# A change to a kernel

A Trainium2 kernel in raw Bass. Each change is traced through the code before it is run; then its result is given, and at the end why.

## The inputs

From the reference program:

~~~python
D_MODEL = 1024
BATCH = 1
SEQ = 1024
DEPTH = 1
N_MIXERS = 3
RMS_EPS = 1e-6
BLOCK = 128
NEG = -1e30
SWA_HEAD_DIM = 64
SWA_HEADS = D_MODEL // SWA_HEAD_DIM
SWA_KV_HEADS = SWA_HEADS // 8
SWA_GROUP = SWA_HEADS // SWA_KV_HEADS
WINDOW = 128
SB_HEAD_DIM = 64
SB_HEADS = D_MODEL // SB_HEAD_DIM
RET_QK_DIM = 256
RET_HEADS = D_MODEL // RET_QK_DIM
RET_V_DIM = 2 * RET_QK_DIM
D_FF = 4 * D_MODEL
N_A = len(range(0, DEPTH, N_MIXERS))
N_B = len(range(1, DEPTH, N_MIXERS))
N_C = len(range(2, DEPTH, N_MIXERS))
GRID_W = 64
CTX_LEN = 256
MLA_HEADS = 8
QK_NOPE = 64
QK_ROPE = 32
QK_DIM = QK_NOPE + QK_ROPE
V_DIM = 64
Q_LORA = 384
KV_LORA = 256
ROPE_THETA = 10000.0
Q_BLOCK = 128
F_GROUPS = 4
F_GROUP_DIM = 128
D_F = F_GROUPS * F_GROUP_DIM
OFF_Q = 0
OFF_KV = OFF_Q + Q_LORA
OFF_KPE = OFF_KV + KV_LORA
OFF_F = OFF_KPE + QK_ROPE
OFF_GA = OFF_F + D_F
OFF_GB = OFF_GA + D_MODEL
N_IN = OFF_GB + D_MODEL
N_EXPERTS = 16
D_EXPERT = 512
CAPACITY_FACTOR = 2
EPS = 1e-6
def setup_inputs(seed=0):
    out = dict(first_inputs(seed))
    for name, value in second_inputs(seed + 1).items():
        if name != "x":
            out[name + "_2"] = value
    return out
def setup_inputs(seed=0):
    import zlib
    import numpy as np
    out = dict(_drawn_inputs(seed))
    spreads = {}
    factors = {'attn_norm': 5.4,
     'mlp_norm': 3.021,
     'final_norm': 2.885,
     'swa_sinks': 2.858,
     'ctx_2': 8.0,
     'c_ctx_2': 8.0,
     'b_mod_2': 4.457,
     'norm1_g_2': 8.0,
     'q_a_norm_g_2': 8.0,
     'kv_a_norm_g_2': 8.0,
     'w_q_up_2': 4.603,
     'q_norm_g_2': 8.0,
     'k_norm_g_2': 8.0,
     'norm2_g_2': 8.0}
    for name, (base, spread) in spreads.items():
        noise = np.random.default_rng([zlib.crc32(name.encode()), seed]).standard_normal(out[name].shape)
        drawn = base * np.exp(spread * noise) if base else spread * noise
        out[name] = __import__('jax').numpy.asarray(drawn.astype(out[name].dtype))
    for name, factor in factors.items():
        out[name] = (out[name] * factor).astype(out[name].dtype)
    return out
~~~

## The kernel

This version passes the check below. Parts that the changes do not touch are left out, as marked.

~~~python
from contextlib import ExitStack
import numpy as np
import concourse.bass as bass
from concourse import mybir
F32 = mybir.dt.float32
F32R = mybir.dt.float32r
U32 = mybir.dt.uint32
ALU = mybir.AluOpType
ACT = mybir.ActivationFunctionType
AX = mybir.AxisListType
P = 128
T = 1024
TC = 256
TA = T + TC
EPS = 1e-6
KB = 1024
MLA_SCALE = 96.0 ** -0.5
O_CONST = 0
O_RING = 7 * KB
N_RAW, N_HL = 3, 4
O_HL = O_RING + N_RAW * 4 * KB
O_X = O_HL + N_HL * 8 * KB
O_U = O_X + 32 * KB
O_V = O_U + 64 * KB
# ... lines 25 to 28 left out
    def wait_ge(self, sem, value):
        if self.met.get(id(sem), 0) < value:
            self.met[id(sem)] = value
            self.e.wait_ge(sem, value)
class Steps:
    def __init__(self, sem):
        self.sem, self.value, self.taken = sem, {}, 0
    def plan(self, *steps):
        for s in steps:
            assert s not in self.value, s
            self.value[s] = len(self.value) + 1
# ... lines 40 to 43 left out
    def one(self, *step):
        self.taken += 1
        assert self.value[step] == self.taken, (step, self.value[step], self.taken)
        return self.sem, 1
class Loads:
    def __init__(self, sem):
        self.sem = sem
    def at(self, n):
        return self.sem, 16 * n
class Stage:
    def __init__(self, sem, name, pool=True):
        self.pe, self.act, self.dve = (Steps(sem(f"{name}_{e}")) for e in ("products", "act", "dve"))
        self.pool = Steps(sem(f"{name}_pool")) if pool else None
# ... lines 57 to 60 left out
def f(ap):
    return ap.bitcast(F32)
def mm3(e, o, l, r, first, last, skip=False):
    e.matmul(o, l[0], r[0], start=first, stop=False, skip_group_check=skip)
    e.matmul(o, l[0], r[1], start=False, stop=False, skip_group_check=skip)
    return e.matmul(o, l[1], r[0], start=False, stop=last, skip_group_check=skip)
def _program(nc, A, out, ctx):
    def sem(name):
        return ctx.enter_context(nc.semaphore(name))
    base = (nc.sbuf_base + 31) // 32 * 32
    ctx.enter_context(nc.sbuf_tensor("arena", [P, ARENA // 4], F32))
    psum = ctx.enter_context(nc.psum_tensor("psum", [P, 8, 512], F32))
    def at(name, shape, off, dt=F32):
        return nc.alloc_sbuf_tensor_at(name, [P] + list(shape), dt, offset=base + off)
    def pair(name, shape, off_hi, off_lo):
        return at(name + "_hi", shape, off_hi, F32R), at(name + "_lo", shape, off_lo, F32R)
    def bank(b, lo=0, hi=512):
        return psum[:, b, lo:hi]
    def two(b, c0=0, c1=1024):
        return psum[:, b:b + 2, :].rearrange("p b n -> p (b n)")[:, c0:c1]
    def half(i):
        return slice(512 * i, 512 * i + 512)
    ident = at("ident", [128], O_CONST)
# ... lines 84 to 89 left out
    small = at("small", [128], O_CONST + 5120)
# ... lines 91 to 94 left out
    GQA, GKVA = vec[:, 40:43], vec[:, 43:45]
    BMOD = vec[:, 48:96]
    SINK = vec[:, 96:112]
    EPSV = vec[:, 112:113]
    INV1024, INV384, INV256 = vec[:, 113:114], vec[:, 114:115], vec[:, 115:116]
    INV_EPS, EPSEPS = vec[:, 117:119], vec[:, 119:120]
    GQD, GKD, GQK = vec[:, 124:125], vec[:, 125:126], vec[:, 126:127]
# ... lines 102 to 107 left out
    def next_banks(n=1, but=()):
        b = turn[0]
        while b + n > 8 or set(but) & set(range(b, b + n)):
            b = (b + 1) % 8
        turn[0] = (b + n) % 8
        return b
    emptied = {}
    def claim(pe, b, n=1):
        for i in range(b, b + n):
            for mark in emptied.pop(i, ()):
                pe.wait_ge(*mark)
    def hand_over(b, n, *marks):
        for i in range(b, b + n):
# ... lines 121 to 127 stand in the diff
    w_hl = [pair(f"w{i}", [1024], O_HL + i * 8 * KB, O_HL + i * 8 * KB + 4 * KB) for i in range(N_HL)]
    w_raw_free = [None] * N_RAW
    w_hi, w_lo = sem("w_hi_made"), sem("w_lo_made")
    def tile(name, i, done, width=1024):
# ... lines 132 to 142 left out
    def load_tile(sp, t):
        x = tiles[t]
        if x.raw_before is not None:
            sp.wait_ge(w_lo, x.raw_before + 1)
        for mark in (w_raw_free[x.slot] or ()) if x.load == 1 else ():
            sp.wait_ge(*mark)
# ... lines 149 to 154 stand in the diff
            act.wait_ge(*w_in[x.slot].at(x.load))
            if x.place_before is not None:
# ... lines 157 to 171 stand in the diff
        return w_hl[tiles[t].place]
    def cols(w, k, n):
        return w[0][:, k * n:(k + 1) * n], w[1][:, k * n:(k + 1) * n]
    def ch(t, k, c0=0, c1=1024):
        return t[0][:, k, c0:c1], t[1][:, k, c0:c1]
    class Norm:
        def __init__(self, name, sg, n, sq, inv, width=T, slot=0, but=(), scale=None, col=0):
# ... lines 179 to 184 left out
        def plan_banks(self, but=()):
            self.b = next_banks(self.banks, but)
        def buf(self, k):
            return self.sq[1 + k % (len(self.sq) - 1) if k else 0][:, 0:self.w]
        def square(self, act, k, x, *marks):
# ... lines 190 to 194 left out
            scale = 1.0 if self.scale is None else self.scale[:, k:k + 1]
            act.e.activation(self.buf(k), x, ACT.Square, scale=scale).then_inc(*self.s.act.one(self.name, "sq", k))
        def add(self, dve, k):
            dve.wait_ge(*self.s.act(self.name, "sq", k))
            if k > 1:
                dve.wait_ge(*self.s.dve(self.name, "add", k - 1))
            dve.e.tensor_tensor(self.buf(0), self.buf(0), self.buf(k), ALU.add).then_inc(
                *self.s.dve.one(self.name, "add", k))
# ... lines 203 to 211 left out
        def root(self, act, *marks):
            act.wait_ge(*self.s.pe(self.name, "sum"))
            for mark in marks:
                act.wait_ge(*mark)
            act.e.activation(st[:, self.slot, self.col], psum[:, self.b_sum, 0:self.nb], ACT.Sqrt,
                             bias=EPSV).then_inc(*self.s.act.one(self.name, "sd"))
# ... lines 218 to 245 left out
        def __init__(self, name, nm, gain, src, dst, n=8, shift=None):
# ... lines 247 to 258 left out
        def done(self, k):
            return (self.nm.s.pool if self.of_pool(k) else self.nm.s.dve)(self.name, "lo", k)
# ... lines 261 to 295 left out
        def on_pool(self, pool):
            for k in range(self.n):
                if self.of_pool(k):
                    self.lo(pool, k).then_inc(*self.nm.s.pool.one(self.name, "lo", k))
    class NormH(Norm):
        def __init__(self, name, sg, n, sq, inv, warm=None, **other):
# ... lines 302 to 338 left out
        def root(self, act, i):
            act.wait_ge(*self.s.pe(self.name, "sum", i))
            act.e.activation(st[:, self.slot, 4 * i:4 * i + 4], psum[:, self.b_sums[i], 0:4], ACT.Sqrt,
                             bias=EPSV).then_inc(*self.s.act.one(self.name, "sd", i))
# ... lines 343 to 349 left out
        def rows(self, pe, dg):
            claim(pe, self.b, 2)
            for i in range(2):
                pe.wait_ge(*self.s.dve(self.name, "dg", i))
                pe.e.matmul(bank(self.b + i), ones[:], dg[:, 4 * i:4 * i + 4, :].rearrange("p a b -> p (a b)"),
                            start=True, stop=True).then_inc(*self.s.pe.one(self.name, "row", i))
# ... lines 356 to 369 left out
        def done(self, k, i=1):
            return self.nm.s.dve(self.name, "lo", 0, i) if k == 0 else super().done(k)
# ... lines 372 to 412 left out
    X = at("X", [8, 1024], O_X)
    x_in = [Loads(sem(f"x_in{i}")) for i in range(4)]
    sq = [at(f"sq{i}", [1024], O_V + (48 + 4 * i) * KB) for i in range(3)]
    dg = at("dg", [8, P], O_V + 56 * KB)
    tmp = [at(f"tmp{i}", [1024], O_V + 4 * i * KB) for i in range(2)]
    U = pair("U", [8, 1024], O_U, O_U + 32 * KB)
# ... lines 419 to 439 left out
        for dst, src in ((ident, "ident"), (ones, "ones"), (vec, "vec"), (gq, "gq"), (gk, "gk"), (rope, "rope")):
# ... lines 441 to 498 left out
    B_T, B_O = vt_b, (kv_b[2], kv_b[3])
# ... lines 500 to 572 left out
        tiles[T_Q[j]].done = sw.pe("q", j, 1)
# ... lines 574 to 580 left out
        src = bank(B_T[i]).rearrange("p (n h d) -> p n h d", n=4, h=2)
# ... lines 582 to 587 left out
            pool.e.dma_start(bS[z][:], A["bias"][z]).then_inc(bias_in[z].sem, 16)
# ... lines 589 to 601 left out
                pool.e.dma_start(bS[(j + 3) % 2][:], A["bias"][j + 3]).then_inc(bias_in[(j + 3) % 2].sem, 16)
# ... lines 603 to 785 left out
                    dve.e.tensor_tensor(sink_e, sink_e, ssum(j), ALU.add).then_inc(*sw.dve.one("sum", j))
# ... lines 787 to 1028 left out
        tiles[T_UP[i]].done = ml.pe("up", i, 1)
# ... lines 1030 to 1048 left out
        who, i = mod_jobs[n]
# ... lines 1050 to 1107 left out
                    dve.e.tensor_tensor(lo, relu[h][:], f(hi), ALU.subtract).then_inc(*ml.dve.one("lo", i, h))
# ... lines 1109 to 1170 left out
    CSH1, CSC1 = mod[:, 48:56], mod[:, 56:64]
# ... lines 1172 to 1278 left out
    fo = Stage(sem, "fourier", pool=False)
# ... lines 1280 to 1325 left out
        def one(g):
            act.wait_ge(*fo.pe("e", g))
            act.e.activation(ex[:, 3 * g:3 * g + 3], psum[:, g_b[g] + 1, 0:3], ACT.Copy,
                             accum_out=y512[:, g:g + 1]).then_inc(*fo.act.one("e", g))
# ... lines 1330 to 1388 left out
            e.tensor_tensor(fo_[:, 1:512], a[:, 1:512], b[:, 511:0:-1], ALU.subtract).then_inc(*fo.dve.one("fo", g))
# ... lines 1390 to 1454 left out
    def four_pe(pe):
# ... lines 1456 to 1502 left out
        over_positions(1)
        over_channels(3)
# ... lines 1505 to 1511 stand in the diff
    gbs = [at(f"gb{i}", [1024], O_V + (40 + 4 * i) * KB) for i in range(2)]
    tsb = [at(f"tsb{i}", [1024], O_V + (48 + 4 * i) * KB) for i in range(2)]
    ctx_in = Loads(sem("ctx_in"))
    ts_out = [Loads(sem(f"ts_out{i}")) for i in range(2)]
    gb = Stage(sem, "gate_b", pool=False)
# ... lines 1517 to 1519 left out
    for j in range(8):
# ... lines 1521 to 1538 left out
        if j == 4:
            for k in range(8):
                gb.dve.plan(("ct", k))
                gb.act.plan(("ch", k))
# ... lines 1543 to 1548 stand in the diff
            pool.wait_ge(*gb.dve("fo", j, 1))
            pool.e.dma_start(A["ts"][j], tsb[j % 2][:]).then_inc(ts_out[j % 2].sem, 16)
    def gates_b_act(act):
        for j in range(8):
# ... lines 1553 to 1556 left out
            for i in range(2):
                act.wait_ge(*gb.pe("gb", j, i))
                if j > 1:
                    act.wait_ge(*gb.dve("fo", j - 2, i))
                act.e.activation(gbs[j % 2][:, half(i)], bank(gb_b[j, i]), ACT.Sigmoid).then_inc(
                    *gb.act.one("gb", j, i))
            if j == 2:
                nc_.root(act)
            make_hi(act, T_FO[j] + 3)
# ... lines 1566 to 1572 stand in the diff
            if j == 1:
                for k in range(1, 8):
                    nc_.add(dve, k)
            make_lo(dve, T_FO[j] + 3)
            for i in range(2):
                dve.wait_ge(*gb.pe("fo", j, i))
                dve.wait_ge(*gb.act("gb", j, i))
                if j > 1:
                    dve.wait_ge(*ts_out[j % 2].at(j // 2))
                dve.e.tensor_tensor(tsb[j % 2][:, half(i)], bank(fo_b[j, i]), gbs[j % 2][:, half(i)],
                                    ALU.mult).then_inc(*gb.dve.one("fo", j, i))
            if j == 2:
                nc_.diag(dve, cdg)
            if j == 4:
                dve.wait_ge(*gb.pe("nc", "row"))
                for k in range(8):
                    if k > 1:
                        dve.wait_ge(*gb.dve("cl", k - 2))
# ... lines 1591 to 1597 stand in the diff
            if j == 2:
                nc_.sums(pe)
# ... lines 1600 to 1603 left out
            for i in range(2):
# ... lines 1605 to 1608 left out
                m.then_inc(*gb.pe.one("gb", j, i))
                hand_over(b, 1, gb.act("gb", j, i))
            w = use(pe, T_FO[j])
            for i in range(2):
                b = fo_b[j, i]
                claim(pe, b)
                for g in range(4):
                    pe.wait_ge(*y_mark(g))
# ... lines 1617 to 1725 stand in the diff
        w = use(pe, T_GA[j])
        for i in range(2):
# ... lines 1728 to 1731 left out
            m.then_inc(*la.pe.one("ga", j, i))
            hand_over(b, 1, la.act("ga", j, i))
    def latent_pe(pe):
# ... lines 1735 to 1743 left out
        for k in range(2):
            w = use(pe, T_KVA[k])
            for i in range(3):
                b = la_b["k", k, i]
                claim(pe, b)
                for kc in range(8):
                    if i < 2:
# ... lines 1751 to 1848 stand in the diff
    q_b, k_b = {}, {}
    v_b = (7, 5)
# ... lines 1851 to 1858 left out
    for n in range(10):
        k_b[n] = next_banks()
# ... lines 1861 to 1878 stand in the diff
        hd.act.plan(("v", n))
        hd.dve.plan(("v", n))
    T_VUP = tile("w_vup", 0, hd.pe("v", 9))
# ... lines 1882 to 1885 left out
    def by_head(D, n, c0=0, c1=96):
        return D[:, n, :].rearrange("p (h d) -> p h d", h=8)[:, :, c0:c1]
# ... lines 1888 to 1909 stand in the diff
            for k in range(2):
# ... lines 1911 to 1917 stand in the diff
        if n > 1:
# ... lines 1919 to 1927 left out
    def v_copy(n, x):
        return vq[:, n, :, 1:3, :] if x else vq[:, n, :, 0:4:3, :], bank(v_b[n % 2]).rearrange(
            "p (c a d) -> p c a d", c=4, a=2)
    def heads_act(act):
        for i3 in range(3):
            make_hi(act, T_QUP[i3] + 3)
            for n2 in (1, 3):
                d, s = q_copy(i3, n2)
# ... lines 1936 to 1974 stand in the diff
            for n2 in (0, 2):
# ... lines 1976 to 1978 left out
        make_lo(dve, T_KUP + 3)
# ... lines 1980 to 2025 stand in the diff
        for s in range(2):
# ... lines 2027 to 2031 left out
        pool.e.tensor_tensor(D, D, rot[:].rearrange("p (n d) -> p n d", n=8), ALU.add).then_inc(
# ... lines 2033 to 2039 stand in the diff
        rotate(pool, kpe[:, 0:8, :], rope[:, :, 0:32], rope[:, :, 32:64], lambda x: (x + "k",))
# ... lines 2041 to 2045 left out
        for s in range(2):
            pool.e.tensor_tensor(sr[:, :, :, s, :], sr[:, :, :, s, :], gr[:, :, 1 - s, :].unsqueeze(1).to_broadcast(
# ... lines 2048 to 2054 stand in the diff
                   rope[:, n, 32:64].unsqueeze(1).to_broadcast([P, 8, 32]), lambda x: (x + "q", n))
    F_AO = (len(tiles) - T_Q[7] - 1) % N_HL
# ... lines 2057 to 2069 left out
    S = psum[:, 0:5, :].rearrange("p b n -> p (b n)")
# ... lines 2071 to 2075 left out
    def s_of(m, c0=0, c1=TA):
# ... lines 2077 to 2335 left out
    def attn_dve(dve):
        def turn_heads(who, h, i):
            D, nb, dst = heads_of(who)
            w = min(512, nb * P - 512 * i)
            hi, lo = (x[0:96, 512 * i:512 * i + w] for x in dst[h % 2])
# ... lines 2341 to 2348 stand in the diff
                m = dve.e.tensor_tensor(lo, src, f(hi), ALU.subtract)
            m.then_inc(*at_s.dve.one(who, h, i))
# ... lines 2351 to 2354 left out
        def part(m, i):
            dve.wait_ge(*at_s.pe("logits", m - 1 + i))
            dve.e.tensor_reduce(nmp[m // 2 % 2][:, i:i + 1], s_of(m, *((256, TA) if i else (0, 256))), AX.X, ALU.max,
                                negate=True).then_inc(*at_s.dve.one("part", m, i))
# ... lines 2359 to 2479 left out
    def merge_pool(pool):
        def gates(j):
            pool.e.dma_start(gal[j % 2][:], A["gas"][j]).then_inc(ga_in[j % 2].sem, 16)
# ... lines 2483 to 2490 stand in the diff
        pool.wait_ge(*at_s.dve("split", 3, 1))
        for i in range(4):
# ... lines 2493 to 2495 left out
        pool.e.dma_start(r1b[:], A["r1s"].to_broadcast([P, 1024])).then_inc(r1_in.sem, 16)
        for j in range(2, 8):
            pool.wait_ge(*mg.dve("sum", j - 2))
# ... lines 2499 to 2532 left out
        def add(j, sl, *mark):
            dve.wait_ge(*mg.dve("ga", j, mark[0] if mark else 1))
            dve.wait_ge(*ts_in[j % 2].at(j // 2 + 1))
            dve.e.tensor_tensor(mtm[j % 2][:, sl], mtm[j % 2][:, sl], tsl[j % 2][:, sl], ALU.add).then_inc(
                *mg.dve.one("sum", j, *mark))
# ... lines 2538 to 2622 left out
    row = [at(f"row{i}", [1024], O_V + (40 + 4 * i) * KB) for i in range(5)]
# ... lines 2624 to 2701 left out
        e.tensor_reduce(su8, aff[:], AX.X, ALU.add).then_inc(*rt.dve.one("sum"))
# ... lines 2703 to 2997 left out
    with nc.Block() as block:
        @block.sync
        def _(e):
# ... lines 3001 to 3006 left out
                sp.wait_ge(*row_out[k].at(4 if k == 0 else 3))
# ... lines 3008 to 3014 stand in the diff
        def _(e):
# ... lines 3016 to 3020 left out
        def _(e):
# ... lines 3022 to 3026 left out
        def _(e):
# ... lines 3028 to 3041 left out
    inv = (1.0 / (np.float32(10000.0) ** (np.arange(8, dtype=np.float32) / np.float32(8)))).astype(np.float32)
# ... lines 3043 to 3067 left out
    def cols(w, n):
        k, m = w.shape
        return np.ascontiguousarray(
            w.reshape(k // 128, 128, m // n, n).transpose(2, 1, 0, 3).reshape(m // n, 128, k // 128 * n))
# ... lines 3072 to 3132 left out
~~~

## The check

Each version is built for the chip and then run in the instruction-level simulator with its race detector on. The run must end, and the outputs must be finite and agree with the reference within bounds. A version can fail by a data race, a semaphore race, a deadlock, NaN or inf, wrong values, a read of memory that it has not written, or a refusal by the build. The simulator fills memory that was never written with NaN and refuses most reads of bytes that still belong to an earlier tile.

## Change 1, to the kernel above

~~~diff
--- before.py
+++ after.py
@@ -121,7 +121,7 @@
             emptied[i] = marks
     class Tile:
         def __init__(self, name, i, width, done):
-            self.name, self.i, self.width, self.done = name, i, width, done
+            self.name, self.i, self.width, self.done, self.side = name, i, width, done, 0
     tiles = []
     w_raw = [at(f"raw{i}", [1024], O_RING + i * 4 * KB) for i in range(N_RAW)]
     w_in = [Loads(sem(f"raw_in{i}")) for i in range(N_RAW)]
@@ -149,6 +149,12 @@
         sp.e.dma_start(w_raw[x.slot][:, 0:x.width], A[x.name][x.i]).then_inc(w_in[x.slot].sem, 16)
     made = {"hi": 0, "lo": 0}
     resume_at = {}
+    def parts_of(x):
+        src, (hi, lo) = w_raw[x.slot][:, 0:x.width], w_hl[x.place]
+        if not x.side:
+            return src, hi[:, 0:x.width], lo[:, 0:x.width]
+        both = hi[:, 0:2 * x.width].rearrange("p (k s c) -> p k s c", s=2, c=x.side)
+        return src.rearrange("p (k c) -> p k c", c=x.side), both[:, :, 0, :], both[:, :, 1, :]
     def make_hi(act, upto):
         while made["hi"] <= min(upto, len(tiles) - 1):
             x = tiles[made["hi"]]
@@ -157,15 +163,15 @@
                 act.wait_ge(*tiles[x.place_before].done)
             for mark in resume_at.get(made["hi"], ()):
                 act.wait_ge(*mark)
-            act.e.activation(w_hl[x.place][0][:, 0:x.width], w_raw[x.slot][:, 0:x.width], ACT.Copy).then_inc(w_hi, 1)
+            src, hi, _ = parts_of(x)
+            act.e.activation(hi, src, ACT.Copy).then_inc(w_hi, 1)
             made["hi"] += 1
     def make_lo(dve, upto):
         while made["lo"] <= min(upto, len(tiles) - 1):
             x = tiles[made["lo"]]
             dve.wait_ge(w_hi, made["lo"] + 1)
-            hi, lo = w_hl[x.place]
-            dve.e.tensor_tensor(lo[:, 0:x.width], w_raw[x.slot][:, 0:x.width], f(hi[:, 0:x.width]),
-                                ALU.subtract).then_inc(w_lo, 1)
+            src, hi, lo = parts_of(x)
+            dve.e.tensor_tensor(lo, src, f(hi), ALU.subtract).then_inc(w_lo, 1)
             made["lo"] += 1
     def use(pe, t):
         pe.wait_ge(w_lo, t + 1)
@@ -1505,7 +1511,8 @@
         over_positions(2)
         over_positions(3)
     cT = at("cT", [8, 256], O_V + 8 * KB)
-    HC = pair("HC", [8, 256], O_V + 16 * KB, O_V + 24 * KB)
+    HC = at("HC_hi", [8, 256], O_V, F32R)
+    HCl = [at(f"HC_lo{i}", [4, 256], O_V + (28 + 28 * i) * KB, F32R) for i in range(2)]
     csq = [at(f"csq{i}", [256], O_V + (32 + i) * KB) for i in range(2)]
     ctmp = [at(f"ctmp{i}", [256], O_V + (34 + i) * KB) for i in range(2)]
     cdg = at("cdg", [2, P], O_V + 36 * KB)
@@ -1543,6 +1550,8 @@
                 gb.dve.plan(("cl", k))
         T_GB.append(tile("w_gb", j, gb.pe("gb", j, 1)))
         T_FO.append(tile("w_fo", j, gb.pe("fo", j, 1), 512))
+    def hc(k):
+        return HC[:, k, :], HCl[k // 4][:, k % 4, :]
     def gates_b_pool(pool):
         pool.e.dma_start(cT[:], A["ctxT"]).then_inc(ctx_in.sem, 16)
         for j in range(8):
@@ -1566,7 +1575,7 @@
             if j == 4:
                 for k in range(8):
                     act.wait_ge(*gb.dve("ct", k))
-                    act.e.activation(HC[0][:, k, :], ctmp[k % 2][:], ACT.Identity,
+                    act.e.activation(HC[:, k, :], ctmp[k % 2][:], ACT.Identity,
                                      bias=CSH1[:, k:k + 1]).then_inc(*gb.act.one("ch", k))
     def gates_b_dve(dve):
         for j in range(8):
@@ -1591,7 +1600,7 @@
                     dve.e.scalar_tensor_tensor(ctmp[k % 2][:], cT[:, k, :], CSC1[:, k:k + 1], bank(nc_.b, 0, 256),
                                                ALU.mult, ALU.mult).then_inc(*gb.dve.one("ct", k))
                     dve.wait_ge(*gb.act("ch", k))
-                    dve.e.scalar_tensor_tensor(HC[1][:, k, :], ctmp[k % 2][:], CSH1[:, k:k + 1], f(HC[0][:, k, :]),
+                    dve.e.scalar_tensor_tensor(HCl[k // 4][:, k % 4, :], ctmp[k % 2][:], CSH1[:, k:k + 1], f(HC[:, k, :]),
                                                ALU.add, ALU.subtract).then_inc(*gb.dve.one("cl", k))
     def gates_b_pe(pe):
         for j in range(8):
@@ -1617,109 +1626,61 @@
                     m = mm3(pe.e, bank(b), cols(w, g, 128), ch(Y, g, 512 * i, 512 * i + 512), g == 0, g == 3)
                 m.then_inc(*gb.pe.one("fo", j, i))
                 hand_over(b, 1, gb.dve("fo", j, i))
-    cqr = at("cqr", [3, 1024], O_X)
-    ckr = at("ckr", [2, TA], O_X + 12 * KB)
+    cq = [pair(f"cq{k}", [1024], O_V + (32 + 8 * k) * KB, O_V + (36 + 8 * k) * KB) for k in range(3)]
+    ck = pair("ck", [2, TA], O_V + 8 * KB, O_V + 18 * KB)
+    qs = [at(f"qs{i}", [1024], O_X + 4 * i * KB) for i in range(2)]
+    ks = [at(f"ks{i}", [TA], O_X + (8 + 5 * i) * KB) for i in range(2)]
+    kpT = at("kpT", [TA], O_X + 18 * KB)
     kpe = at("kpe", [10, 32], O_X + 30 * KB)
-    kpT = at("kpT", [TA], O_V)
-    cq = pair("cq", [3, 1024], O_V + 32 * KB, O_V + 44 * KB)
-    ck = pair("ck", [2, TA], O_V + 8 * KB, O_V + 18 * KB)
-    sq3 = [at(f"sq3_{i}", [1024], O_X + (22 + 4 * i) * KB) for i in range(2)]
-    sqk = at("sqk", [1024], O_V + 56 * KB)
-    dg3 = at("dg3", [8, P], O_V + 28 * KB)
-    dgk = at("dgk", [8, P], O_X + 22 * KB)
-    dgc = at("dgc", [2, P], O_CONST + 6 * KB)
-    gas = [at("gas0", [1024], O_X + 26 * KB), at("gas1", [1024], O_V + 56 * KB),
-           at("gas2", [1024], O_V), at("gas3", [1024], O_V + 4 * KB)]
-    ga_out = [Loads(sem(f"ga_out{i}")) for i in range(4)]
-    la = Stage(sem, "latent")
+    twice = at("twice", [32], O_CONST + 2304)
+    gas = [at(f"gas{i}", [1024], O_V + 4 * i * KB) for i in range(2)]
+    ga_out = [Loads(sem(f"ga_out{i}")) for i in range(2)]
+    la = Stage(sem, "latent", pool=False)
     la_b, kp_b, ga_b = {}, {}, {}
     T_QA, T_KVA, T_GA = [], [], []
+    K_COLS = ((0, 512), (512, 1024), (1024, TA))
     for k in range(3):
         for i in range(2):
             la_b["q", k, i] = next_banks()
             la.pe.plan(("q", k, i))
+            la.act.plan(("qhi", k, i), ("qsq", k, i))
             la.dve.plan(("q", k, i))
-        la.act.plan(("nq", "sq", k))
         if k:
-            la.dve.plan(("nq", "add", k))
+            la.dve.plan(("qadd", k))
         T_QA.append(tile("w_qa", k, la.pe("q", k, 1)))
-    n_q = Norm("nq", la, 3, sq3, INV384)
-    class Norm1(Norm):
-        def buf(self, k):
-            return self.sq[0][:, 0:self.w]
-        def square(self, act, k, x, *marks):
-            for mark in marks:
-                act.wait_ge(*mark)
-            if k:
-                act.wait_ge(*self.s.pe(self.name, "part", k - 1))
-            act.e.activation(self.buf(k), x, ACT.Square).then_inc(*self.s.act.one(self.name, "sq", k))
-        def part(self, pe, k):
-            if k == 0:
-                claim(pe, self.b_sum)
-            pe.wait_ge(*self.s.act(self.name, "sq", k))
-            for tb in range(self.nb):
-                m = pe.e.matmul(psum[:, self.b_sum, tb:tb + 1], self.sq[0][:, tb * P:(tb + 1) * P], self.inv,
-                                start=k == 0 and tb == 0, stop=k == self.n - 1 and tb == self.nb - 1,
-                                skip_group_check=True)
-            m.then_inc(*self.s.pe.one(self.name, ("part", "sum")[k == self.n - 1], *([] if k == self.n - 1 else [k])))
-            if k == self.n - 1:
-                hand_over(self.b_sum, 1, self.s.act(self.name, "sd"))
-    n_k = Norm1("nk", la, 2, [sqk], INV256, slot=2)
-    n_c = Norm1("ncc", la, 2, [sq3[1]], INV256, width=TC, col=8)
-    held = (n_k.b_sum, n_c.b_sum)
     for k in range(2):
         for i in range(3):
-            la_b["k", k, i] = next_banks(1, held)
+            la_b["k", k, i] = next_banks()
             la.pe.plan(("k", k, i))
+            la.act.plan(("khi", k, i), ("ksq", k, i))
             la.dve.plan(("k", k, i))
-        la.act.plan(("nk", "sq", k), ("ncc", "sq", k))
-        la.pe.plan(*([("nk", "part", 0), ("ncc", "part", 0)] if k == 0 else [("nk", "sum"), ("ncc", "sum")]))
         T_KVA.append(tile("w_kva", k, la.pe("k", k, 2)))
+    la.dve.plan(("kadd",), ("twice",))
     for i in range(3):
-        kp_b[i] = next_banks(1, held)
+        kp_b[i] = next_banks()
         la.pe.plan(("kp", i))
         la.act.plan(("kp", i))
     T_KPE = tile("w_kpe", 0, la.pe("kp", 2), 256)
-    kt_b = next_banks(1, held)
-    la.pe.plan(("kpt",))
+    tiles[T_KPE].side = 32
+    sum_b, kt_b = next_banks(), next_banks()
+    la.pe.plan(("sums",), ("kpt",))
     la.dve.plan(("kpe",))
+    def cqb(k, c0, c1):
+        return cq[k][0][:, c0:c1], cq[k][1][:, c0:c1]
     def plan_ga(j):
         for i in range(2):
             ga_b[j, i] = next_banks()
             la.pe.plan(("ga", j, i))
             la.act.plan(("ga", j, i))
         T_GA.append(tile("w_ga", j, la.pe("ga", j, 1)))
-    la.pe.plan(("nq", "sum"))
-    for nm, but in ((n_q, held), (n_k, held), (n_c, held)):
-        nm.plan_banks(but)
-        la.act.plan((nm.name, "sd"))
-        la.dve.plan((nm.name, "rs"), (nm.name, "dg"))
-    plan_ga(0)
-    la.pe.plan(*[(x, "row") for x in ("nq", "nk", "ncc")])
-    a_q = Apply("cq", n_q, GQA, lambda k: cqr[:, k, :], lambda k: ch(cq, k), n=3)
-    a_k = Apply("ck", n_k, GKVA, lambda k: ckr[:, k, 0:T], lambda k: ch(ck, k, 0, T), n=2)
-    a_c = Apply("cc", n_c, GKVA, lambda k: ckr[:, k, T:TA], lambda k: ch(ck, k, T, TA), n=2)
-    for j in range(1, 3):
-        plan_ga(j)
-    def ga_slot(j):
-        return j % 2 if j < 3 else 2 + j % 2
-    def ga_before(j):
-        if j == 0:
-            return [la.pe("nq", "sum"), la.pe("ncc", "sum")]
-        if j == 1:
-            return [la.pe("nk", "sum")]
-        if j in (2, 3):
-            return [ga_out[0].at(1) if j == 2 else a_c.done(0), a_c.done(1)]
-        return [a_c.done(0), a_c.done(1)] if j == 4 else [ga_out[ga_slot(j)].at((j - 3) // 2)]
     def ga_act(act, j):
         make_hi(act, min(T_GA[j] + 3, T_VUP))
-        for mark in ga_before(j):
-            act.wait_ge(*mark)
+        s = j % 2
+        if j > 1:
+            act.wait_ge(*ga_out[s].at(j // 2))
         for i in range(2):
             act.wait_ge(*la.pe("ga", j, i))
-            act.e.activation(gas[ga_slot(j)][:, half(i)], bank(ga_b[j, i]), ACT.Sigmoid).then_inc(
-                *la.act.one("ga", j, i))
-        s = ga_slot(j)
+            act.e.activation(gas[s][:, half(i)], bank(ga_b[j, i]), ACT.Sigmoid).then_inc(*la.act.one("ga", j, i))
         act.wait_ge(*la.act("ga", j, 1))
         act.e.dma_start(A["gas"][j], gas[s][:]).then_inc(ga_out[s].sem, 16)
     def ga_pe(pe, j):
@@ -1751,98 +1712,95 @@
                         m = mm3(pe.e, bank(b), cols(w, kc, 128), ch(U, kc, 512 * i, 512 * i + 512), kc == 0, kc == 7)
                     else:
                         pe.wait_ge(*gb.dve("cl", kc))
-                        m = mm3(pe.e, bank(b, 0, 256), cols(w, kc, 128), ch(HC, kc, 0, 256), kc == 0, kc == 7)
+                        m = mm3(pe.e, bank(b, 0, 256), cols(w, kc, 128), hc(kc), kc == 0, kc == 7)
                 m.then_inc(*la.pe.one("k", k, i))
                 hand_over(b, 1, la.dve("k", k, i))
-            n_k.part(pe, k)
-            n_c.part(pe, k)
-        w = use(pe, T_KPE)
-        for i, (src, c0, n) in enumerate(((U, 0, 512), (U, 512, 512), (HC, 0, 256))):
+        w = use(pe, T_KPE)[0]
+        for i, (c0, c1) in enumerate(K_COLS):
             b = kp_b[i]
             claim(pe, b)
             for kc in range(8):
-                m = mm3(pe.e, psum[0:32, b, 0:n], cols(w, kc, 32), ch(src, kc, c0, c0 + n), kc == 0, kc == 7)
+                for x in range(2):
+                    m = pe.e.matmul(psum[0:64, b, 0:c1 - c0], w[:, 64 * kc:64 * kc + 64],
+                                    ch(U, kc, c0, c1)[x] if i < 2 else hc(kc)[x],
+                                    start=(kc, x) == (0, 0), stop=(kc, x) == (7, 1))
             m.then_inc(*la.pe.one("kp", i))
             hand_over(b, 1, la.act("kp", i))
+        claim(pe, sum_b)
+        pe.wait_ge(*la.dve("kadd"))
+        for n in range(18):
+            x, inv = (qs[0][:, n * P:n * P + P], INV384) if n < 8 else (ks[0][:, (n - 8) * P:(n - 7) * P], INV256)
+            m = pe.e.matmul(psum[:, sum_b, n:n + 1], x, inv, start=n == 0, stop=n == 17, skip_group_check=True)
+        m.then_inc(*la.pe.one("sums"))
         claim(pe, kt_b)
-        for i in range(3):
-            pe.wait_ge(*la.act("kp", i))
+        pe.wait_ge(*la.dve("twice"))
         for n in range(10):
-            m = pe.e.transpose(psum[:, kt_b, 32 * n:32 * n + 32], kpT[0:32, n * P:n * P + P], ident[0:32, 0:32])
+            if n % 4 == 0:
+                pe.wait_ge(*la.act("kp", n // 4))
+            m = pe.e.matmul(psum[:, kt_b, 32 * n:32 * n + 32], kpT[0:64, n * P:n * P + P], twice[0:64, :],
+                            start=True, stop=True)
         m.then_inc(*la.pe.one("kpt"))
         hand_over(kt_b, 1, la.dve("kpe"))
-        n_q.sums(pe)
-        ga_pe(pe, 0)
-        n_q.rows(pe, dg3)
-        hand_over(n_q.b, 2, la.dve("cq", "t", 2))
-        n_k.rows(pe, dgk)
-        hand_over(n_k.b, 2, la.dve("ck", "t", 1))
-        n_c.rows(pe, dgc)
-        hand_over(n_c.b, 1, la.dve("cc", "t", 1))
-        for j in range(1, 3):
-            ga_pe(pe, j)
     def latent_act(act):
+        act.wait_ge(*gb.dve("fo", 7, 1))
         for k in range(3):
             make_hi(act, T_QA[k] + 3)
-            n_q.square(act, k, cqr[:, k, :], la.dve("q", k, 1))
+            for i in range(2):
+                act.wait_ge(*la.pe("q", k, i))
+                if (k, i) == (2, 0):
+                    for s in range(2):
+                        act.wait_ge(*ts_out[s].at(4))
+                act.e.activation(cq[k][0][:, half(i)], bank(la_b["q", k, i]), ACT.Copy, scale=GQA[:, k:k + 1]).then_inc(
+                    *la.act.one("qhi", k, i))
+                if (k, i) == (2, 0):
+                    act.wait_ge(*la.dve("qadd", 1))
+                act.e.activation(qs[min(k, 1)][:, half(i)], bank(la_b["q", k, i]), ACT.Square).then_inc(
+                    *la.act.one("qsq", k, i))
         for k in range(2):
             make_hi(act, T_KVA[k] + 3)
-            n_k.square(act, k, ckr[:, k, 0:T], la.dve("k", k, 2))
-            n_c.square(act, k, ckr[:, k, T:TA], la.dve("nq", "add", 2))
+            for i, (c0, c1) in enumerate(K_COLS):
+                b = bank(la_b["k", k, i], 0, c1 - c0)
+                act.wait_ge(*la.pe("k", k, i))
+                act.e.activation(ck[0][:, k, c0:c1], b, ACT.Copy, scale=GKVA[:, k:k + 1]).then_inc(
+                    *la.act.one("khi", k, i))
+                act.e.activation(ks[k][:, c0:c1], b, ACT.Square).then_inc(*la.act.one("ksq", k, i))
         make_hi(act, T_KPE + 3)
-        for i, n in enumerate((512, 512, 256)):
+        for i, (c0, c1) in enumerate(K_COLS):
             act.wait_ge(*la.pe("kp", i))
-            act.e.activation(kpT[0:32, 512 * i:512 * i + n], psum[0:32, kp_b[i], 0:n], ACT.Copy).then_inc(
+            act.e.activation(kpT[0:64, c0:c1], psum[0:64, kp_b[i], 0:c1 - c0], ACT.Copy).then_inc(
                 *la.act.one("kp", i))
-        n_q.root(act)
-        n_k.root(act)
-        n_c.root(act)
-        ga_act(act, 0)
-        for s in range(2):
-            act.wait_ge(*ts_out[s].at(4))
-        a_q.on_act(act)
-        a_k.on_act(act, la.pe("kpt"))
-        a_c.on_act(act)
-        for j in range(1, 3):
-            ga_act(act, j)
     def latent_dve(dve):
         for k in range(3):
             make_lo(dve, T_QA[k] + 3)
             for i in range(2):
-                dve.wait_ge(*la.pe("q", k, i))
-                dve.wait_ge(*gb.pe("fo", 7, 1))
-                dve.e.tensor_copy(cqr[:, k, half(i)], bank(la_b["q", k, i])).then_inc(*la.dve.one("q", k, i))
+                dve.wait_ge(*la.act("qsq", k, i))
+                dve.e.scalar_tensor_tensor(cq[k][1][:, half(i)], bank(la_b["q", k, i]), GQA[:, k:k + 1],
+                                           f(cq[k][0][:, half(i)]), ALU.mult, ALU.subtract).then_inc(
+                                               *la.dve.one("q", k, i))
             if k:
-                n_q.add(dve, k)
+                if k > 1:
+                    dve.wait_ge(*la.dve("qadd", k - 1))
+                dve.e.tensor_tensor(qs[0][:], qs[0][:], qs[1][:], ALU.add).then_inc(*la.dve.one("qadd", k))
         for k in range(2):
             make_lo(dve, T_KVA[k] + 3)
-            for i in range(3):
-                w = (512, 512, 256)[i]
-                dve.wait_ge(*la.pe("k", k, i))
-                dve.e.tensor_copy(ckr[:, k, 512 * i:512 * i + w], bank(la_b["k", k, i], 0, w)).then_inc(
-                    *la.dve.one("k", k, i))
+            for i, (c0, c1) in enumerate(K_COLS):
+                dve.wait_ge(*la.act("ksq", k, i))
+                dve.e.scalar_tensor_tensor(ck[1][:, k, c0:c1], bank(la_b["k", k, i], 0, c1 - c0), GKVA[:, k:k + 1],
+                                           f(ck[0][:, k, c0:c1]), ALU.mult, ALU.subtract).then_inc(
+                                               *la.dve.one("k", k, i))
+        dve.e.tensor_tensor(ks[0][:], ks[0][:], ks[1][:], ALU.add).then_inc(*la.dve.one("kadd"))
+        dve.e.tensor_tensor(twice[0:64, :], ident[0:64, 0:32], ident[0:64, 32:64], ALU.add).then_inc(
+            *la.dve.one("twice"))
         make_lo(dve, T_KPE + 3)
         dve.wait_ge(*la.pe("kpt"))
         dve.e.tensor_copy(kpe[:].rearrange("p a b -> p (a b)"), bank(kt_b, 0, 320)).then_inc(*la.dve.one("kpe"))
-        n_q.diag(dve, dg3)
-        n_k.diag(dve, dgk, la.pe("nq", "sum"))
-        n_c.diag(dve, dgc)
-        make_lo(dve, T_GA[0] + 3)
-        a_q.on_dve(dve, lambda k: [])
-        a_k.on_dve(dve, lambda k: [], a_q.done(1), a_q.done(2))
-        a_c.on_dve(dve, lambda k: [], a_k.done(0), a_k.done(1))
-        for j in range(1, 3):
-            make_lo(dve, min(T_GA[j] + 3, T_VUP))
-    def latent_pool(pool):
-        for ap in (a_q, a_k, a_c):
-            ap.on_pool(pool)
     Q = at("Q", [8, 768], O_X)
     K_ = at("K", [10, 768], O_V + 28 * KB)
     sA = [at(f"sA{i}", [768], O_X + (24 + 3 * i) * KB) for i in range(2)]
-    sP = at("sP", [10, 32], O_V)
+    sP = at("sP", [10, 32], O_X + 24 * KB)
     rot = at("rot", [256], O_V + 58 * KB)
-    ss, kss = small[:, 0:80], small[:, 80:90]
-    rs8 = at("rs8", [80], O_V + 59 * KB)
+    ss, kss, qeps, rk, rk2 = (small[:, a:b] for a, b in ((0, 80), (80, 90), (90, 98), (98, 108), (108, 118)))
+    rs8, rn8 = at("rs8", [80], O_V + 59 * KB), at("rn8", [80], O_V + 59 * KB + 512)
     VV = at("VV", [10, 8, P], O_U, F32R)
     vq = VV[:].rearrange("p n (c b) (a d) -> p n c (b a) d", c=4, a=2)
     hd = Stage(sem, "heads")
@@ -1861,18 +1819,20 @@
         hd.pe.plan(("k", n))
         (hd.act if n % 2 else hd.dve).plan(("k", n))
     T_KUP = tile("w_kup", 0, hd.pe("k", 9))
-    hd.dve.plan(("gqk",), ("ssp",))
+    hd.act.plan(("rootk",))
+    hd.dve.plan(("gqk",), ("qeps",), ("ssp",), ("rk",), ("rk2",))
     hd.pool.plan(*[(x + "k",) for x in ("gain", "rot0", "rot1", "cos", "sum")], ("tcos",), ("tsin0",), ("tsin1",))
     for who, nb in (("q", 8), ("k", 10)):
         hd.act.plan(*[("sq" + who, n) for n in range(nb)], ("sd" + who,))
-        hd.dve.plan(*[("ss" + who, n) for n in range(nb)], *([("add",)] if who == "k" else []), ("rs" + who,))
+        hd.dve.plan(*[("ss" + who, n) for n in range(nb)], *([("mulk",)] if who == "k" else []), ("add" + who,),
+                    ("rs" + who,), *([("rnk",)] if who == "k" else []))
         for n in range(nb):
-            hd.dve.plan(("r" + who, n))
+            hd.dve.plan(("mul" + who, n))
             if who == "k":
                 hd.dve.plan(("pk", n))
             else:
                 hd.pool.plan(*[(x + who, n) for x in ("rot0", "rot1", "cos", "sum")])
-    for j in range(3, 8):
+    for j in range(8):
         plan_ga(j)
     for n in range(10):
         hd.pe.plan(("v", n))
@@ -1888,22 +1848,17 @@
     def heads_pe(pe):
         for i3 in range(3):
             w = use(pe, T_QUP[i3])
-            for k in range(3):
-                pe.wait_ge(*a_q.done(k))
             for n2 in range(4):
                 b = q_b[i3, n2]
                 claim(pe, b)
                 for i in range(2):
                     n = 2 * n2 + i
                     for k in range(3):
-                        m = mm3(pe.e, bank(b, 256 * i, 256 * i + 256), ch(cq, k, n * P, n * P + P), cols(w, k, 256),
+                        m = mm3(pe.e, bank(b, 256 * i, 256 * i + 256), cqb(k, n * P, n * P + P), cols(w, k, 256),
                                 k == 0, k == 2)
                 m.then_inc(*hd.pe.one("q", i3, n2))
                 hand_over(b, 1, (hd.act if n2 % 2 else hd.dve)("q", i3, n2))
         w = use(pe, T_KUP)
-        for x in (a_k, a_c):
-            for k in range(2):
-                pe.wait_ge(*x.done(k))
         for n in range(10):
             b = k_b[n]
             claim(pe, b)
@@ -1911,7 +1866,7 @@
                 m = mm3(pe.e, bank(b), ch(ck, k, n * P, n * P + P), cols(w, k, 512), k == 0, k == 1)
             m.then_inc(*hd.pe.one("k", n))
             hand_over(b, 1, (hd.act if n % 2 else hd.dve)("k", n))
-        for j in range(3, 8):
+        for j in range(8):
             ga_pe(pe, j)
     def v_pe(pe, n):
         w = use(pe, T_VUP)
@@ -1936,39 +1891,39 @@
                 act.wait_ge(*hd.pe("q", i3, n2))
                 act.e.activation(d, s, ACT.Copy).then_inc(*hd.act.one("q", i3, n2))
         act.wait_ge(*la.dve("kpe"))
-        for k in range(2):
-            act.wait_ge(*a_c.done(k))
         act.e.activation(sP[:], kpe[:], ACT.Square).then_inc(*hd.act.one("sqp"))
         make_hi(act, T_KUP + 3)
         for n in range(1, 10, 2):
             d, s = k_copy(n)
             act.wait_ge(*hd.pe("k", n))
-            act.wait_ge(*ga_out[1].at(1))
             act.e.activation(d, s, ACT.Copy).then_inc(*hd.act.one("k", n))
-        act.wait_ge(*ga_out[0].at(2))
+        act.wait_ge(*hd.dve("qeps"))
+        act.e.activation(rk, psum[:, sum_b, 8:18], ACT.Sqrt, bias=EPSV).then_inc(*hd.act.one("rootk"))
+        act.wait_ge(*hd.dve("ssp"))
         for n in range(8):
             for i3 in range(3):
                 act.wait_ge(*(hd.act if n // 2 % 2 else hd.dve)("q", i3, n // 2))
             if n > 1:
                 act.wait_ge(*hd.dve("ssq", n - 2))
             act.e.activation(sA[n % 2][:], Q[:, n, :], ACT.Square).then_inc(*hd.act.one("sqq", n))
-        act.wait_ge(*hd.dve("ssq", 7))
-        act.e.activation(rs8[:, 0:64], ss[:, 0:64], ACT.Sqrt, bias=EPSV, scale=1.0 / 96).then_inc(*hd.act.one("sdq"))
-        ga_act(act, 3)
+        act.wait_ge(*hd.dve("addq"))
+        act.e.activation(rs8[:, 0:64], ss[:, 0:64], ACT.Sqrt, scale=1.0 / 96).then_inc(*hd.act.one("sdq"))
+        ga_act(act, 0)
         for n in range(10):
             act.wait_ge(*(hd.act if n % 2 else hd.dve)("k", n))
             act.wait_ge(*(hd.dve("ssk", n - 2) if n > 1 else hd.dve("ssq", 6 + n)))
             act.e.activation(sA[n % 2][:, 0:512].rearrange("p (h d) -> p h d", h=8), by_head(K_, n, 0, 64),
                              ACT.Square).then_inc(*hd.act.one("sqk", n))
-        act.wait_ge(*hd.dve("add"))
-        act.wait_ge(*hd.dve("rq", 7))
+        act.wait_ge(*hd.dve("addk"))
+        act.wait_ge(*hd.dve("mulq", 7))
         act.e.activation(rs8[:], ss, ACT.Sqrt, bias=EPSV, scale=1.0 / 96).then_inc(*hd.act.one("sdk"))
-        for j in range(4, 8):
+        for j in range(1, 8):
             ga_act(act, j)
     def v_act(act, n):
         d, s = v_copy(n, 0)
         act.wait_ge(*hd.pe("v", n))
-        act.e.activation(d, s, ACT.Copy).then_inc(*hd.act.one("v", n))
+        act.wait_ge(*hd.dve("rk"))
+        act.e.activation(d, s, ACT.Copy, scale=rk[:, n:n + 1]).then_inc(*hd.act.one("v", n))
     def heads_dve(dve):
         for i3 in range(3):
             make_lo(dve, T_QUP[i3] + 3)
@@ -1980,46 +1935,67 @@
         for n in range(0, 10, 2):
             d, s = k_copy(n)
             dve.wait_ge(*hd.pe("k", n))
-            dve.wait_ge(*ga_out[1].at(1))
             dve.e.tensor_copy(d, s).then_inc(*hd.dve.one("k", n))
         dve.e.scalar_tensor_tensor(GQK, GQD, MLA_SCALE, GKD, ALU.mult, ALU.mult).then_inc(*hd.dve.one("gqk"))
+        dve.wait_ge(*la.pe("sums"))
+        dve.e.tensor_scalar(qeps, psum[:, sum_b, 0:8], EPS, 96 * EPS, ALU.add, ALU.mult).then_inc(*hd.dve.one("qeps"))
         dve.wait_ge(*hd.act("sqp"))
         dve.e.tensor_reduce(kss, sP[:], AX.X, ALU.add).then_inc(*hd.dve.one("ssp"))
+        dve.wait_ge(*hd.act("rootk"))
+        dve.e.reciprocal(rk, rk).then_inc(*hd.dve.one("rk"))
+        dve.wait_ge(*hd.dve("rk"))
+        dve.e.tensor_tensor(rk2, rk, rk, ALU.mult).then_inc(*hd.dve.one("rk2"))
         for n in range(8):
             dve.wait_ge(*hd.act("sqq", n))
             dve.e.tensor_reduce(ss[:, 8 * n:8 * n + 8], sA[n % 2][:].rearrange("p (h d) -> p h d", h=8), AX.X,
                                 ALU.add).then_inc(*hd.dve.one("ssq", n))
+            if n == 3:
+                make_lo(dve, T_GA[3])
+        by_n = ss.rearrange("p (n h) -> p n h", h=8)
+        dve.wait_ge(*hd.dve("ssq", 7))
+        dve.e.tensor_tensor(by_n[:, 0:8], by_n[:, 0:8], qeps.unsqueeze(2).to_broadcast([P, 8, 8]), ALU.add).then_inc(
+            *hd.dve.one("addq"))
         dve.wait_ge(*hd.act("sdq"))
         dve.e.reciprocal(rs8[:, 0:64], rs8[:, 0:64]).then_inc(*hd.dve.one("rsq"))
         dve.wait_ge(*hd.dve("rsq"))
         for n in range(8):
             dve.e.tensor_tensor(by_head(Q, n), by_head(Q, n), rs8[:, 8 * n:8 * n + 8].unsqueeze(2).to_broadcast(
-                [P, 8, 96]), ALU.mult).then_inc(*hd.dve.one("rq", n))
-        make_lo(dve, T_GA[6])
+                [P, 8, 96]), ALU.mult).then_inc(*hd.dve.one("mulq", n))
+        make_lo(dve, T_GA[4])
         for n in range(10):
             dve.wait_ge(*hd.act("sqk", n))
             dve.e.tensor_reduce(ss[:, 8 * n:8 * n + 8], sA[n % 2][:, 0:512].rearrange("p (h d) -> p h d", h=8), AX.X,
                                 ALU.add).then_inc(*hd.dve.one("ssk", n))
         dve.wait_ge(*hd.dve("ssk", 9))
-        dve.e.tensor_tensor(ss.rearrange("p (n h) -> p n h", h=8), ss.rearrange("p (n h) -> p n h", h=8),
-                            kss.unsqueeze(2).to_broadcast([P, 10, 8]), ALU.add).then_inc(*hd.dve.one("add"))
-        make_lo(dve, T_GA[7])
+        dve.e.tensor_tensor(by_n, by_n, rk2.unsqueeze(2).to_broadcast([P, 10, 8]), ALU.mult).then_inc(
+            *hd.dve.one("mulk"))
+        dve.wait_ge(*hd.dve("mulk"))
+        dve.e.tensor_tensor(by_n, by_n, kss.unsqueeze(2).to_broadcast([P, 10, 8]), ALU.add).then_inc(
+            *hd.dve.one("addk"))
+        make_lo(dve, T_GA[5])
         dve.wait_ge(*hd.act("sdk"))
         dve.e.reciprocal(rs8[:], rs8[:]).then_inc(*hd.dve.one("rsk"))
         dve.wait_ge(*hd.dve("rsk"))
+        dve.e.tensor_tensor(rn8[:].rearrange("p (n h) -> p n h", h=8), rs8[:].rearrange("p (n h) -> p n h", h=8),
+                            rk.unsqueeze(2).to_broadcast([P, 10, 8]), ALU.mult).then_inc(*hd.dve.one("rnk"))
+        dve.wait_ge(*hd.dve("rnk"))
         dve.wait_ge(*hd.pool("sumk"))
         for n in range(10):
-            r = rs8[:, 8 * n:8 * n + 8].unsqueeze(2)
-            dve.e.tensor_tensor(by_head(K_, n, 0, 64), by_head(K_, n, 0, 64), r.to_broadcast([P, 8, 64]),
-                                ALU.mult).then_inc(*hd.dve.one("rk", n))
+            dve.e.tensor_tensor(by_head(K_, n, 0, 64), by_head(K_, n, 0, 64), rn8[:, 8 * n:8 * n + 8].unsqueeze(2)
+                                .to_broadcast([P, 8, 64]), ALU.mult).then_inc(*hd.dve.one("mulk", n))
             dve.e.tensor_tensor(by_head(K_, n, 64, 96), kpe[:, n, :].unsqueeze(1).to_broadcast([P, 8, 32]),
-                                r.to_broadcast([P, 8, 32]), ALU.mult).then_inc(*hd.dve.one("pk", n))
-            if n == 2:
-                make_lo(dve, T_VUP)
+                                rs8[:, 8 * n:8 * n + 8].unsqueeze(2).to_broadcast([P, 8, 32]), ALU.mult).then_inc(
+                                    *hd.dve.one("pk", n))
+            if n == 6:
+                make_lo(dve, T_GA[6])
+        make_lo(dve, T_VUP)
     def v_dve(dve, n):
-        d, s = v_copy(n, 1)
+        (d, s), hi = v_copy(n, 1), v_copy(n, 0)[0]
         dve.wait_ge(*hd.act("v", n))
-        dve.e.tensor_tensor(d, s, f(v_copy(n, 0)[0]), ALU.subtract).then_inc(*hd.dve.one("v", n))
+        for a in range(2):
+            m = dve.e.scalar_tensor_tensor(d[:, :, a, :], s[:, :, a, :], rk[:, n:n + 1], f(hi[:, :, a, :]), ALU.mult,
+                                           ALU.subtract)
+        m.then_inc(*hd.dve.one("v", n))
     def rotate(pool, D, cos, sin, step):
         Dr, sr = (x.rearrange("p n (a s i) -> p n a s i", a=2, s=2) for x in (D, sin))
         Rt = rot[:].rearrange("p (n a s i) -> p n a s i", n=8, a=2, s=2)
@@ -2033,7 +2009,6 @@
             *hd.pool.one(*step("sum")))
     def heads_pool(pool):
         pool.wait_ge(*hd.act("sqp"))
-        pool.wait_ge(*ga_out[1].at(1))
         pool.e.tensor_tensor(kpe[:], kpe[:], gk[:].unsqueeze(1).to_broadcast([P, 10, 32]), ALU.mult).then_inc(
             *hd.pool.one("gaink"))
         pool.wait_ge(*hd.pool("gaink"))
@@ -2048,7 +2023,7 @@
                 [P, 8, 2, 8]), ALU.mult).then_inc(*hd.pool.one(f"tsin{s}"))
         pool.wait_ge(*hd.pool("tsin1"))
         for n in range(8):
-            pool.wait_ge(*hd.dve("rq", n))
+            pool.wait_ge(*hd.dve("mulq", n))
             if n:
                 pool.wait_ge(*hd.pool("sumq", n - 1))
             rotate(pool, by_head(Q, n, 64, 96), rope[:, n, 0:32].unsqueeze(1).to_broadcast([P, 8, 32]),
@@ -2341,8 +2316,8 @@
             src = psum[0:96, t_bank(who, h, i), 0:w]
             dve.wait_ge(*at_s.act(who, h, i))
             if (who, h) == ("turn_k", 0):
-                for s in range(2, 4):
-                    dve.wait_ge(*ga_out[s].at(s))
+                for s in range(2):
+                    dve.wait_ge(*ga_out[s].at(4))
             if who == "turn_q":
                 m = dve.e.scalar_tensor_tensor(lo, src, GQK[0:96, :], f(hi), ALU.mult, ALU.subtract)
             else:
@@ -2483,8 +2458,7 @@
             pool.e.dma_start(tsl[j % 2][:], A["ts"][j]).then_inc(ts_in[j % 2].sem, 16)
         for s in range(2):
             pool.wait_ge(*ts_out[s].at(4))
-        for s, n in enumerate((2, 1, 2, 3)):
-            pool.wait_ge(*ga_out[s].at(n))
+            pool.wait_ge(*ga_out[s].at(4))
         for j in range(2):
             pool.wait_ge(*at_s.pe("logits", 55 + 8 * j))
             gates(j)
@@ -3008,7 +2982,7 @@
         @block.gpsimd
         def _(e):
             pool = Eng(e)
-            for stage in (in_pool, swa_pool, so_pool, mlp_pool, four_pool, gates_b_pool, latent_pool, heads_pool,
+            for stage in (in_pool, swa_pool, so_pool, mlp_pool, four_pool, gates_b_pool, heads_pool,
                           merge_pool, router_pool, moe_pool):
                 stage(pool)
         @block.scalar
~~~

### Trace

1. The hunks in order.
- `Tile.side`, `parts_of`, `make_hi`, `make_lo`: an interleaved hi/lo layout for a tile with `side` set.
- `HC` moves to O_V+0..8K. `HCl` takes O_V+28..32K and 56..60K. `hc(k)` is the accessor.
- Latent buffers: `cq[k]` at O_V+32..56K, `ck` at 8..28K, `qs` at O_X+0..8K, `ks` at 8..18K, `kpT` at 18..23K, `twice` in the constants, `gas` at O_V+0..8K with two slots.
- Latent plan: the `Norm` objects and `held` go. `sum_b, kt_b = next_banks(), next_banks()` and step `("sums",)` come in.
- Latent bodies: ACT writes hi and squares from PSUM, DVE writes lo, and PE forms 18 sum columns in `sum_b`.
- Heads: `qeps`, `rk`, `rk2`, `rn8` are new. All eight `ga` jobs now stand here. `v` is scaled by `rk`.
- Waits on `ga_out` change to `.at(4)`, and `latent_pool` leaves the Pool list.

2. `parts_of` for `w_kpe`: width 256, side 32. `hi[:, 0:512]` becomes [k=8, s=2, c=32], `both[:, :, 0, :]` receives hi and slot 1 receives lo. PE reads `w[:, 64*kc:64*kc+64]`, so the last slice is 448..512, all written. With M=64, partitions 0..31 hold the hi products and 32..63 the lo products. `twice` adds two 32-column pieces of the identity, so the transpose product sums the halves. Each operand pairing is written before its `use`, through `w_lo`.

3. Do the moved `HC` buffers land on live data? `cT` ends at 16K, `HC` ends at 8K, `HCl[0]` is 28..32K below `csq` at 32K, and `HCl[1]` starts at 56K where `tsb` ends. ACT writes `HC` after `gb.dve("ct", k)`, itself behind `gb.pe("nc", "row")`. What the Fourier stage kept at these offsets stands in omitted lines, so it is left aside.

4. Latent overwrites. `latent_act` opens with `act.wait_ge(*gb.dve("fo", 7, 1))`. That covers the last `fo` product and the `gbs` reads, hence O_V+40..48K for `cq[1]`. `csq`, `ctmp`, `cdg` at 32..37K and `cT` were consumed at j ≤ 4. `cq[2]` covers `tsb`, and at (k, i) = (2, 0) ACT waits `ts_out[s].at(4)`, four stores per slot. DVE's lo writes wait `la.act("qsq", k, i)`, which follows that wait. `qs[1]` is reused at k=2 only after `qadd` 1. These accesses are ordered.

5. `kpT`: columns 0..511 come from `kp` 0, 512..1023 from `kp` 1, the rest from `kp` 2. PE waits at n = 0, 4, 8 for indices 0, 1, 2, which matches. `Q` at O_X+0..24K covers `qs`, `ks` and `kpT`. Its copies wait `hd.pe("q", ...)`, behind the PE reads in program order, and the Trainium skill says matmuls start and complete in that order. `sP` shares bytes with `sA[0]`, and the new `act.wait_ge(*hd.dve("ssp"))` stands before the first `sqq`.

6. `K_` at O_V+28..58K covers `HCl[0]` and `cq`. It is first written after `hd.pe("k", n)`, by which time all `q` and `kp` products are complete. Removal of `ga_out[1].at(1)` there is matched by `gas` no longer lying at 56K.

7. `gas` slots: j=2 waits at(1), j=7 waits at(3), and consumers wait at(4). With eight jobs over two slots, four stores each, the counts agree. `gas` lies on `HC`, whose last PE read precedes `ga` 0 in PE order.

8. How long does `sum_b` have to live? PE fills it in `latent_pe` and increments `la.pe("sums")`. Its readers are in the heads stage:
- DVE: `dve.e.tensor_scalar(qeps, psum[:, sum_b, 0:8], ...)`, after the loop `for n in range(0, 10, 2)` that waits `hd.pe("k", n)` up to n=8.
- ACT: `act.e.activation(rk, psum[:, sum_b, 8:18], ACT.Sqrt, bias=EPSV)`, after `hd.pe("k", 9)` and `hd.dve("qeps")`.

What reserves the bank until then? `kt_b` gets `hand_over(kt_b, 1, la.dve("kpe"))`. No `hand_over(sum_b, ...)` appears. The `held` exclusion has been removed.

9. Bank allocation. `next_banks` with n=1 and no exclusion returns `turn[0]` and steps it modulo 8. The loop `for n in range(10): ... k_b[n] = next_banks()` excludes nothing, so `k_b[0..7]` takes eight consecutive banks, which is every bank whatever `turn` was. One of them is `sum_b`. If the omitted `q_b` lines take one bank each for 12 products, `sum_b` at position s gives `q` index 6 at s+8 and `k` index 2 at s+16; the argument needs only the printed k loop.

10. Does `claim(pe, b)` protect it? `claim` waits only for marks in `emptied`. For this bank they name earlier readers, such as a q or k copy, never `qeps` or `rootk`. So a k product with n ≤ 7 overwrites the sums before either reader: DVE cannot issue `qeps` before `hd.pe("k", 8)`. On every schedule the sums are gone when read. `rk` is then the root of signed K projections plus EPS, so negative entries can make NaN, and `qeps` is meaningless.

11. Is there also an unordered pair? After k 9 PE enters `for j in range(8): ga_pe(pe, j)`. The 16 `ga_b` banks also come from plain `next_banks()`, so `sum_b` is reached within the first eight. Under the count of step 9, k 2 is at s+16, k 9 at s+23, and `ga_b[0, 0]` at s+24, `sum_b` again. Its `claim` waits for the k copy's mark. The weights do not hold it back either: `make_lo(dve, T_KUP + 3)` precedes the k copies, and it prepares the tiles after `w_kup`, which by the printed plan order are `T_GA[0..2]`. Six banks thus become writable without waiting for `qeps`.

12. So a `ga` matmul writing `sum_b` and the DVE and ACT reads of it are tied by nothing: the readers wait on k products, which precede `ga`, and PE waits on copies, which precede the readers. The Trainium skill states that a TensorE write and a VectorE or ScalarE read of one bank and quadrant at once is a `PSUM_COLLISION`, with no arbitration by the hardware.

13. Remaining places. `addq`, `mulk`, `addk`, `rnk` have same-engine waits before their readers. The `rk` reciprocal waits `rootk`, and `v_act` waits `hd.dve("rk")`. `v_dve` reads `rk` on DVE behind `hd.dve("rk")`. No further fault appears in these lines.

14. Ranking. The missing release of `sum_b` gives certain corruption and an unordered PSUM access around the same moment. The `ga` write is free once k 9 is done, while `rootk` still waits for the k 9 copy and `qeps`. The race detector should therefore report the bank before a NaN from `rk` is met. NaN or wrong values are the next candidates. Forecast: a data race on the `sum_b` bank.

Verdict before the run: it fails with a data race (chance of passing: 4 in 100).

### Result

The version failed with a data race.

~~~text
PsumBankConflict: PSUM bank conflict (core 0): DVE READ(psum) and the earlier PE WRITE(psum) both use PSUM bank 5, partitions 0-31, and nothing orders them: the earlier instruction is PE instruction #6590 and engine DVE is only synchronized with PE instructions through #6575.
Prior Instruction I-15486 :  PE Matmult out=[dt.float32@psum_set+2560:[[4096, 128], [1, 512]]] in=[dt.float32r@U_hi_77_set+2048:[[8192, 128], [1, 512]], dt.float32r@w0_lo_63_set+256:[[1024, 128], [1, 128]]] start_tensor_calc=False stop_tensor_calc=False tile_size=(128, 128) tile_position=(0, 0) 
Current Instruction I-6606 : DVE TensorScalarPtr out=[dt.float32@small_56_set+90:[[128, 128], [1, 8]]] in=[dt.float32@psum_set+2560:[[4096, 128], [1, 8]], 0.000001, 0.000096] op0=AluOpType.add reverse0=False op1=AluOpType.mult reverse1=False apply_transpose=False is_tensor_scalar_addr=False is_scalar_tensor_tensor=False is_tensor_tensor_scan=False negate_second_output=False  update:S[heads_dve]++1
~~~

## Why change 1 failed

Another version passed the same check. Against the failing version (the hunks that bear on the fault; 3 others are left out):

~~~diff
--- before.py
+++ after.py
@@ -1664,7 +1665,7 @@
     tiles[T_KPE].side = 32
     sum_b, kt_b = next_banks(), next_banks()
     la.pe.plan(("sums",), ("kpt",))
-    la.dve.plan(("kpe",))
+    la.dve.plan(("qeps",), ("msk",), ("kpe",))
     def cqb(k, c0, c1):
         return cq[k][0][:, c0:c1], cq[k][1][:, c0:c1]
     def plan_ga(j):
@@ -1732,6 +1733,7 @@
             x, inv = (qs[0][:, n * P:n * P + P], INV384) if n < 8 else (ks[0][:, (n - 8) * P:(n - 7) * P], INV256)
             m = pe.e.matmul(psum[:, sum_b, n:n + 1], x, inv, start=n == 0, stop=n == 17, skip_group_check=True)
         m.then_inc(*la.pe.one("sums"))
+        hand_over(sum_b, 1, la.dve("msk"))
         claim(pe, kt_b)
         pe.wait_ge(*la.dve("twice"))
         for n in range(10):
@@ -1792,6 +1794,9 @@
         dve.e.tensor_tensor(twice[0:64, :], ident[0:64, 0:32], ident[0:64, 32:64], ALU.add).then_inc(
             *la.dve.one("twice"))
         make_lo(dve, T_KPE + 3)
+        dve.wait_ge(*la.pe("sums"))
+        dve.e.tensor_scalar(qeps, psum[:, sum_b, 0:8], EPS, 96 * EPS, ALU.add, ALU.mult).then_inc(*la.dve.one("qeps"))
+        dve.e.tensor_copy(rk, psum[:, sum_b, 8:18]).then_inc(*la.dve.one("msk"))
         dve.wait_ge(*la.pe("kpt"))
         dve.e.tensor_copy(kpe[:].rearrange("p a b -> p (a b)"), bank(kt_b, 0, 320)).then_inc(*la.dve.one("kpe"))
     Q = at("Q", [8, 768], O_X)
@@ -1897,23 +1901,26 @@
             d, s = k_copy(n)
             act.wait_ge(*hd.pe("k", n))
             act.e.activation(d, s, ACT.Copy).then_inc(*hd.act.one("k", n))
-        act.wait_ge(*hd.dve("qeps"))
-        act.e.activation(rk, psum[:, sum_b, 8:18], ACT.Sqrt, bias=EPSV).then_inc(*hd.act.one("rootk"))
+        act.e.activation(rk, rk, ACT.Sqrt, bias=EPSV).then_inc(*hd.act.one("rootk"))
         act.wait_ge(*hd.dve("ssp"))
         for n in range(8):
             for i3 in range(3):
                 act.wait_ge(*(hd.act if n // 2 % 2 else hd.dve)("q", i3, n // 2))
             if n > 1:
                 act.wait_ge(*hd.dve("ssq", n - 2))
+            if n == 3:
+                make_hi(act, T_GA[3])
             act.e.activation(sA[n % 2][:], Q[:, n, :], ACT.Square).then_inc(*hd.act.one("sqq", n))
         act.wait_ge(*hd.dve("addq"))
         act.e.activation(rs8[:, 0:64], ss[:, 0:64], ACT.Sqrt, scale=1.0 / 96).then_inc(*hd.act.one("sdq"))
         ga_act(act, 0)
+        make_hi(act, T_GA[4])
         for n in range(10):
             act.wait_ge(*(hd.act if n % 2 else hd.dve)("k", n))
             act.wait_ge(*(hd.dve("ssk", n - 2) if n > 1 else hd.dve("ssq", 6 + n)))
             act.e.activation(sA[n % 2][:, 0:512].rearrange("p (h d) -> p h d", h=8), by_head(K_, n, 0, 64),
                              ACT.Square).then_inc(*hd.act.one("sqk", n))
+        make_hi(act, T_GA[5])
         act.wait_ge(*hd.dve("addk"))
         act.wait_ge(*hd.dve("mulq", 7))
         act.e.activation(rs8[:], ss, ACT.Sqrt, bias=EPSV, scale=1.0 / 96).then_inc(*hd.act.one("sdk"))
@@ -1937,8 +1944,6 @@
             dve.wait_ge(*hd.pe("k", n))
             dve.e.tensor_copy(d, s).then_inc(*hd.dve.one("k", n))
         dve.e.scalar_tensor_tensor(GQK, GQD, MLA_SCALE, GKD, ALU.mult, ALU.mult).then_inc(*hd.dve.one("gqk"))
-        dve.wait_ge(*la.pe("sums"))
-        dve.e.tensor_scalar(qeps, psum[:, sum_b, 0:8], EPS, 96 * EPS, ALU.add, ALU.mult).then_inc(*hd.dve.one("qeps"))
         dve.wait_ge(*hd.act("sqp"))
         dve.e.tensor_reduce(kss, sP[:], AX.X, ALU.add).then_inc(*hd.dve.one("ssp"))
         dve.wait_ge(*hd.act("rootk"))
~~~

The summation products write `sum_b`, but nothing hands that bank over, and its readers come only in the heads stage. `claim` waits for nothing but marks in `emptied`, and `next_banks()` with no exclusion cycles all eight banks.

DVE's `qeps` read follows the wait for `hd.pe("k", 8)`. PE needs no mark from `qeps`, so it continues through k 9 into `ga`. The reported matmul reads `U_hi` at 2048 and `w0_lo` at 256, which is chunk kc = 2 of a first-half `ga` product. If only matmuls are numbered, #6575 plus 6 for k 9 plus 9 gives #6590, likely `("ga", 0, 0)`. Its output at 2560 is bank 5, the bank that DVE reads.

A k product with n ≤ 7 had already overwritten the sums. That write is ordered before the read, so the message does not name it.

The repair reads both parts early into `qeps` and `rk`, and `hand_over(sum_b, 1, la.dve("msk"))` makes the next writer wait. This cures the fault. ACT's root then reads SBUF, behind `la.dve("kpe")`.

The deciding rule comes from the code: `claim` protects a bank only by its handed-over marks. A chip would be harmed too: the sums are lost, and the Trainium skill's PSUM page makes an overlapping access a `PSUM_COLLISION` (not run).

The trace in hindsight. The forecast was right. Steps 8 to 12 decided it: no release of `sum_b`, k products over every bank, then `ga` free to write. Step 11's `ga_b[0, 0]` at s+24 agrees with the message's count; its q positions rested on left-out lines.

Step 13 places same-engine waits before the readers of `addq` and `addk`, but ACT reads both, and it waits for each; only `mulk` and `rnk` are read on DVE. Step 13 is also false where it says: "No further fault appears in these lines." At n = 3 DVE runs `make_lo(dve, T_GA[3])`. ACT has made hi only up to `T_KUP + 3`, which is `T_GA[2]`. ACT makes `T_GA[3]` in `ga_act(act, 0)`, behind `addq`, and stops earlier at n = 6 on `ssq` 4, which DVE has not reached. That is a deadlock, not run because the race came first. The passing version adds `make_hi(act, T_GA[3])` at n = 3, and likewise for `T_GA[4]` and `T_GA[5]`.

To carry over. When a change drops a bank exclusion and lets a later stage read a PSUM bank, check that a handed-over mark names the last reader before the allocator comes round to it. When `make_lo` calls are moved, check that ACT makes the matching hi before it waits on anything DVE does afterwards.
